# A change to a kernel

A Trainium2 kernel in raw Bass. Each change is traced through the code before it is run; then its result is given, and at the end why.

## The inputs

From the reference program:

~~~python
D_MODEL = 1024
BATCH = 1
SEQ = 256
DEPTH = 1
N_ATTN_HEADS = 8
SUB_HEAD_DIM = 64
V_HEAD_DIM = 2 * SUB_HEAD_DIM
ATTN_WIDTH = N_ATTN_HEADS * V_HEAD_DIM
ROPE_THETA = 10000.0
Q_BLOCK = 128
LAMBDA_BASE = 0.8
LAMBDA_AMP = 0.6
LAMBDA_RATE = 0.3
LRU_WIDTH = 1024
LRU_BLOCKS = 8
LRU_BLOCK_DIM = LRU_WIDTH // LRU_BLOCKS
CONV_WIDTH = 4
CONV_PAD_LEFT = (CONV_WIDTH - 1) // 2
CONV_PAD_RIGHT = CONV_WIDTH - 1 - CONV_PAD_LEFT
LRU_C = 8.0
N_DIRECTIONS = 2
N_GATED_BRANCHES = 2
PROJ_WIDTH = 3 * ATTN_WIDTH + 2 * LRU_WIDTH + N_GATED_BRANCHES * D_MODEL
SPLIT_POINTS = (ATTN_WIDTH, 2 * ATTN_WIDTH, 3 * ATTN_WIDTH,
                3 * ATTN_WIDTH + LRU_WIDTH, 3 * ATTN_WIDTH + 2 * LRU_WIDTH)
N_GROUPS = 4
EXPERTS_PER_GROUP = 4
N_EXPERTS = N_GROUPS * EXPERTS_PER_GROUP
TOP_K_IN_GROUP = 2
EXPERT_HIDDEN = 512
TOKEN_BLOCK = 128
RMS_EPS = 1e-6
DEPTH_2 = 2
HEAD_DIM = 64
N_HEADS = 4
BRANCH_WIDTH = N_HEADS * HEAD_DIM
N_BRANCHES = 4
MLA_Q_RANK = 192
MLA_V_DIM = 64
def setup_inputs(seed=0):
    out = dict(first_inputs(seed))
    for name, value in second_inputs(seed + 1).items():
        if name != "x":
            out[name + "_2"] = value
    return out
def setup_inputs(seed=0):
    import zlib
    import numpy as np
    out = dict(_drawn_inputs(seed))
    spreads = {}
    factors = {'q_norm_gain': 4.316,
     'k_norm_gain': 2.798,
     'lambda_k2': 5.161,
     'lru_ba': 8.0,
     'lru_bi': 5.261,
     'b_group_router': 4.428,
     'b_expert_router': 3.267,
     'mla_q_norm_2': 8.0,
     'mla_kv_norm_2': 8.0,
     'nsa_pos_2': 4.771,
     'nsa_b1_2': 8.0,
     'nsa_b2_2': 8.0,
     'b_merge_2': 8.0}
    for name, (base, spread) in spreads.items():
        noise = np.random.default_rng([zlib.crc32(name.encode()), seed]).standard_normal(out[name].shape)
        drawn = base * np.exp(spread * noise) if base else spread * noise
        out[name] = __import__('jax').numpy.asarray(drawn.astype(out[name].dtype))
    for name, factor in factors.items():
        out[name] = (out[name] * factor).astype(out[name].dtype)
    return out
~~~

## The kernel

This version passes the check below. Parts that the changes do not touch are left out, as marked.

~~~python
import math
from contextlib import ExitStack
import numpy as np
import concourse.bass as bass
from concourse import mybir
P = 128
SEQ = 256
NT = SEQ // P
D = 1024
NC = D // P
PROJ = 7168
HEADS = 8
# ... lines 13 to 70 left out
def two_blocks(nc, w, out, dbg=None):
# ... lines 72 to 74 left out
    with ctx:
# ... lines 76 to 99 left out
        with nc.sbuf_tensor("arena", [P, 12 * SLOT], f32) as arena:
# ... lines 101 to 139 left out
        tile_used = sem("tile_used")
# ... lines 141 to 179 left out
        a_pt = sem("a_pt")
# ... lines 181 to 207 left out
        l_copied = sem("l_copied")
# ... lines 209 to 613 left out
                last = dve.tensor_tensor(xs, xs, o, ALU.add)
            last.then_inc(x_rows, 1)
        def free_both(dve, count):
            dve.wait_ge(x_rows, count)
            for p in range(2):
                dve.nop().then_inc(block_free[p], 1)
        def keep_warm(pe, b, square, n):
            for _ in range(n):
                pe.matmul(bank(b)[:, 0:P], square, square, start=True, stop=True)
        def first_pe(pe):
            pe.wait_ge(pairs_clear, 1)
            keep_warm(pe, 7, slot(6)[:, 0:P], WARM_START)
            pe.wait_ge(par_in, 16)
            for t in range(NT):
                turn_late_pe(pe, 0, xn, t)
            keep_warm(pe, 3, slot(6)[:, 0:P], WARM_TURNED)
            first_feature_tile(pe, 0, 0, act_hi, act_lo, 0)
            pe.wait_ge(turned_lo, 4)
            for i in range(1, 4):
                feature_tile(pe, i, i // 2, i % 2, act_hi, act_lo)
            def lru_products(d):
                for c in range(NC):
                    n = d * NC + c
                    if n >= 4:
                        pe.wait_ge(lru_sig, 2 * (n - 3))
                    for m in range(2):
                        last = pe.matmul(bank(4 + c % 4)[:, m * SEQ:(m + 1) * SEQ], lru_w[:, m, n, :],
                                         fm(2)[:, c, :], start=True, stop=True)
                    last.then_inc(lru_mm, 1)
            for i in range(4, 16):
                token_tile(pe, i, i // 2, i % 2, act_hi, act_lo)
                if i == LRU_FIRST:
                    pe.wait_ge(conv_ready, 1)
                    pe.wait_ge(lru_w_in, 32)
                    lru_products(0)
                if i == LRU_SECOND:
                    lru_products(1)
            for i in range(16, FILL_FROM):
                feature_tile(pe, i, i // 2, i % 2, act_hi, act_lo)
            at = [4 * FILL_FROM]
            def fill(n):
                for _ in range(n):
                    i, k = at[0] // 4, at[0] % 4
                    if at[0] == 4 * T_LRUO:
                        pe.wait_ge(mid_lo_ready, 1)
                    a_hi, a_lo = (act_hi, act_lo) if i < T_LRUO else (mid_hi, mid_lo)
                    feature_tile(pe, i, i // 2, i % 2, a_hi, a_lo, k0=k, k1=k + 1)
                    at[0] += 1
            pe.wait_ge(lru_sig, 32)
            for z in range(2):
                pe.wait_ge(roped, z + 1)
                for b in range(4):
                    if z:
                        pe.wait_ge(qk_copied, b + 1)
                    for hh in range(2):
                        for t in range(NT):
                            last = pe.transpose(bank(4 + b)[:, hh * SEQ + t * P:hh * SEQ + (t + 1) * P],
                                                tm(10 + z)[:, t, (2 * b + hh) * P:(2 * b + hh + 1) * P], ident)
                    last.then_inc(qk_turned, 1)
                fill(FILL_TURN[z])
            def scores(g):
                hp, t = g // 2, g % 2
                if g:
                    pe.wait_ge(a_exp, 4 * g)
                else:
                    pe.wait_ge(qk_copied, 8)
                for hh in range(2):
                    for c in range(2):
                        rows = slice(c * SUB, (c + 1) * SUB)
                        last = pe.matmul(bank(4 + c)[:, hh * SEQ:(hh + 1) * SEQ],
                                         qT[rows, 2 * hp + hh, t * P:(t + 1) * P], kT[rows, 2 * hp + hh, :],
                                         start=True, stop=True)
                last.then_inc(a_scores, 1)
            scores(0)
            fill(FILL_FIRST)
            for g in range(GA):
                hp = g // 2
                p = a_probs(g)
                pt = a_probs_turned(g).rearrange("p (s k) -> p s k", s=4)
                if g + 1 < GA:
# ... lines 694 to 701 stand in the diff
                                            p[:, hh, kt * P:(kt + 1) * P], ident)
                last.then_inc(a_turned, 1)
                fill(FILL_BETWEEN)
                pe.wait_ge(a_pt, g + 1)
                if g:
                    pe.wait_ge(a_out, g)
                for hh in range(2):
                    for kt in range(NT):
                        last = pe.matmul(bank(7)[:, hh * VD:(hh + 1) * VD], pt[:, 2 * hh + kt, :],
                                         v_tm[:, kt, (2 * hp + hh) * VD:(2 * hp + hh + 1) * VD],
                                         start=(kt == 0), stop=(kt == 1))
                last.then_inc(a_pv, 1)
            left = 4 * FILL_TO - at[0]
            fill(left // 2)
            pe.wait_ge(a_out, GA)
            turn_late_pe(pe, 1, o_tm, 0)
            fill(left - left // 2 - 1)
            turn_late_pe(pe, 1, o_tm, 1)
            fill(1)
            first_feature_tile(pe, 32, 16, act_hi, act_lo, 1)
            pe.wait_ge(turned_lo, 8)
            for i in range(33, 36):
                feature_tile(pe, i, i // 2, i % 2, act_hi, act_lo)
            out_tiles(pe, T_OUT, T_OUT // 2, mid_hi, mid_lo, lambda h: pe.wait_ge(mid_lo_ready, 2 + h))
        def first_act(act):
            own = Own(act, act_own)
            roots_ready(act)
            for t in range(NT):
                act.wait_ge(x_in[t], 16)
                norm_act(act, 0, t)
            high(act, 0, parts=(0,))
            act.wait_ge(par_in, 16)
            turn_act(act, 0, act_hi, G1, (0, 1))
            high(act, 0, parts=(1,))
            turn_act(act, 0, act_hi, G1, (2, 3))
            high(act, 1)
            for m, name in enumerate(("lru_wa", "lru_wi")):
                act.dma_start(lru_w[:, m, :, :], w[name][0].rearrange("d c i o -> i (d c) o")).then_inc(lru_w_in, 16)
            def read_block(g):
                act.wait_ge(tile_used, halves_of(2 * g + 2))
                src = pair(g)
                if g < 2:
                    nc.scalar.activation(slot(0)[:, g * 1024:(g + 1) * 1024], src, ACT.Copy)\
                        .then_inc(block_free[g % 2], 1)
                elif 8 <= g < 10:
                    nc.scalar.activation(slot(1)[:, (g - 8) * 1024:(g - 7) * 1024], src, ACT.Gelu_apprx_tanh)\
                        .then_inc(block_free[g % 2], 1)
                elif g < 8:
                    if g == 6:
                        act.wait_ge(zeroed, 64)
                    dst = [tm(10), tm(11), tm(6)][(g - 2) // 2]
                    n = (g % 2) * 512
                    nc.scalar.activation(dst[:, :, n:n + 512], src.rearrange("p (t n) -> p t n", t=NT), ACT.Copy)\
                        .then_inc(block_free[g % 2], 1)
                else:
                    if g == 10:
                        act.wait_ge(y_gate_halved, 1)
                        act.wait_ge(lru_mm, 16)
                    for s in range(4):
                        c = 4 * (g - 10) + s
                        last = nc.scalar.activation(slot(8, 2)[:, c * SEQ:(c + 1) * SEQ], src[:, s * SEQ:(s + 1) * SEQ],
                                                    ACT.Tanh, bias=prm("bg", c, c + 1), scale=0.5)
                    last.then_inc(block_free[g % 2], 1)
            half = [4]
            def highs(n):
                for _ in range(n):
                    high(act, half[0] // 2, parts=(half[0] % 2,))
                    half[0] += 1
            def sigmoids(d):
                if d:
                    act.wait_ge(lru_scan, 1)
                for c in range(NC):
                    act.wait_ge(lru_mm, d * NC + c + 1)
                    for m, (dst, b) in enumerate(((r_fm, "ba"), (i_fm, "bi"))):
                        nc.scalar.activation(dst[:, c, :], bank(4 + c % 4)[:, m * SEQ:(m + 1) * SEQ], ACT.Sigmoid,
                                             bias=prm(b, d * NC + c, d * NC + c + 1)).then_inc(lru_sig, 1)
                    if c == 3:
                        highs(1)
            def qk_squares(z):
                for g in (2 + 2 * z, 3 + 2 * z):
# ... lines 782 to 859 left out
            def turned_copy(g):
# ... lines 861 to 865 left out
                nc.scalar.activation(a_probs_turned(g), bank(6), ACT.Copy).then_inc(a_pt, 1)
# ... lines 867 to 2053 left out
        NG = len(GROUPS_L)
        PREPARED = [t == 0 and kind not in ("slc", "win") for kind, t in GROUPS_L]
        ROUNDS = [t + 1 if kind != "cmp" else 1 for kind, t in GROUPS_L]
        FIRST_ROUND = [sum(ROUNDS[:g]) for g in range(NG + 1)]
        NR = FIRST_ROUND[NG]
        SCALED = [sum(ROUNDS[j] for j in range(g) if GROUPS_L[j][0] != "D") for g in range(NG + 1)]
        NS = SCALED[NG]
        WRITES = [kind not in ("cmp", "slc") for kind, t in GROUPS_L]
        OUTS = [sum(WRITES[:g]) for g in range(NG + 1)]
        NO = OUTS[NG]
# ... lines 2064 to 2102 left out
        def round_slots(kind, t, rd):
            if kind not in STACKED:
                return range(4) if t == 0 else range(2 * rd, 2 * rd + 2)
            return (0, 2, 1, 3) if t == 0 or kind == "cmp" else (rd, rd + 2)
# ... lines 2107 to 2134 left out
        def layer_pe(pe, l):
# ... lines 2136 to 2143 left out
            def evicted(g):
                pe.wait_ge(block_free[(BB + g) % 2], (BB + g) // 2 + 1 + rb)
# ... lines 2146 to 2166 left out
            def prepare(kind):
                if kind == "A":
                    filler(4)
                    evicted(1)
                elif kind == "D":
# ... lines 2172 to 2175 left out
                    evicted(4)
# ... lines 2177 to 2216 left out
                    last.then_inc(prep_pe, 1)
                    filler(G[8])
                    pe.wait_ge(prep_dve, 6 + l * 7)
                    for pos in range(CMP_BLOCK):
                        i, n, part = TB + W_CMP + pos // 16, pos % 16, slice(pos % 4 * 2 * NCP, pos % 4 * 2 * NCP + 2 * NCP)
                        if n == 0:
                            raw_landed(pe, i, r)
                        last = pe.matmul(bank(4)[part, 0:CMP_HID], cmp_blocks[:, 2 * NCP * pos:2 * NCP * (pos + 1)],
                                         raw_tile(i)[:, n * P:(n + 1) * P], start=(pos < 4), stop=(pos >= CMP_BLOCK - 4),
                                         tile_position=(0, part.start), skip_group_check=True)
                        if n == 15:
                            last.then_inc(tile_used, 2)
                    filler(G[9], 0, 2)
                    pe.wait_ge(prep_act, 9 + l * 11)
                    pe.wait_ge(fold_ready, 1)
                    pe.matmul(bank(5)[:, 0:2 * NCP], hid_tm, fold, start=True, stop=True).then_inc(prep_pe, 1)
                    filler(G[9], 2, 3)
                    pe.wait_ge(prep_act, 10 + l * 11)
                    for half in range(2):
                        pe.matmul(bank(6)[half * HD:half * HD + HD, 0:NCP], lpar("w2", 0, HD), hidT[:, 0, :],
                                  start=True, stop=True, tile_position=(0, half * HD))
                    pe.matmul(bank(7)[0:NCP, 0:HD], hidT[:, 1, :], lpar("w2", HD, 2 * HD), start=True, stop=True)\
                        .then_inc(prep_pe, 1)
                    filler(G[9], 3, 4)
                    pe.wait_ge(prep_act, 11 + l * 11)
                    pe.wait_ge(prep_dve, 7 + l * 7)
            def scores(g):
                kind, t = GROUPS_L[g]
                n = NCP if kind == "cmp" else (t + 1) * P
                at = score_bank(kind, t)
                if kind in STACKED:
                    for p in range(2):
                        for z in range(2):
                            rows, h = slice(z * HD, (z + 1) * HD), 2 * z + p
                            last = pe.matmul(at[:, h * SEQ:h * SEQ + n], queries_of(kind)[rows, p, t * P:(t + 1) * P],
                                             keys_of(kind, t, h, z), start=True, stop=True)
                    last.then_inc(l_scores, 1)
                    return
                for h in range(H2):
                    last = pe.matmul(at[:, h * SEQ:h * SEQ + n],
                                     qTs[0:rows_of(kind), h, t * P:(t + 1) * P], keys_of(kind, t, h),
                                     start=True, stop=True)
                last.then_inc(l_scores, 1)
            def branch_product(half, br, s0=0, s1=4):
                i, g = TB + branch_tile(half, br), BB + branch_block(half, br)
                if s0 == 0:
                    if half == 0:
                        pe.wait_ge(turned_lo, 4 * k + 4 + BRANCH_ORDER[br] + 1)
                    block_start(pe, g, rb)
                    half_ready(pe, i, 2 * (br % 2), r)
                for s in range(s0, s1):
                    for kc in range(2):
                        at = chunk_at(2 * (br % 2) + kc, 512).start + s * P
                        for q, (a, b) in enumerate(passes(mid_hi, mid_lo, i)):
                            last = pe.matmul(pair(g)[:, s * SEQ:(s + 1) * SEQ], b[:, at:at + P],
                                             a[:, 2 * br + kc, :], start=(kc == 0 and q == 0 and s % 2 == 0),
                                             stop=(kc == 1 and q == 2), skip_group_check=True)
                if s1 == 4:
                    last.then_inc(tile_used, 1)
            prepare("A")
            for g, (kind, t) in enumerate(GROUPS_L):
                if PREPARED[g]:
                    if kind != "A":
                        prepare(kind)
                    scores(g)
                    if kind == "D":
                        filler(11, 2, 4)
                        filler(12, 0, 2)
                        block_start(pe, BB + D_SCORES, rb)
                        scores(g + 1)
                        filler(12, 2, 4)
                for part in AHEAD[g]:
                    step(*part)
                if g + 1 < NG and not PREPARED[g + 1] and kind != "D":
                    pe.wait_ge(l_shift, g + 1 + l * NG)
                    scores(g + 1)
                if kind == "D":
                    pe.wait_ge(l_exp, g + 1 + l * NG)
                kts = 1 if kind == "cmp" else t + 1
                for rd in range(ROUNDS[g]):
# ... lines 2297 to 2304 stand in the diff
                        for kt in range(kts):
                            last = pe.transpose(bank(6)[0:keys, (hh * kts + kt) * P:(hh * kts + kt + 1) * P],
                                                probs[g % 2][:, h, kt * P:kt * P + keys], ident)
# ... lines 2308 to 2317 stand in the diff
                                h = head_at(kind, slots[n + z])
                                cols = (h // 2 * NT + t) * P
                                hh = n + z
                                opens = kind == "cmp" and t == 0 and n == 0 if kind in ("cmp", "slc", "win") else kt == 0
                                last = pe.matmul(bank(7)[z * HD:z * HD + HD, cols:cols + P], values_of(kind, kt, h),
                                                 pTs[0:keys, (hh * kts + kt) * P:(hh * kts + kt + 1) * P],
                                                 start=opens, stop=(kt == kts - 1), tile_position=(0, z * HD),
                                                 skip_group_check=True)
                    last.then_inc(l_pv, 1)
            filler(G[15])
            for half in range(2):
                for br in (2, 3):
                    branch_product(half, br)
            out_tiles(pe, TB + W_OUT, BB + B_LOUT, act_hi, act_lo, lambda h: pe.wait_ge(mid_lo_ready, 2 * l + 4 + h), r, rb,
                      (lambda: turn_rows_pe(pe, k + 2, xn, 0)) if l + 1 < LAYERS else None)
        def layer_act(act, l):
            own = Own(act, l_act_own, l * OWN_ACT)
            r, rb = l * L_TILES, l * (L_BLOCKS // 2)
            k = l * 2 + 3
            def feed(n, parts=(0, 1)):
                high(act, TB + n + ahead(n), r, parts)
            def evict(g):
                act.wait_ge(tile_used, halves_of(TB + 2 * g + 2, r))
                src, c0 = pair(BB + g).rearrange("p (t n) -> p t n", t=NT), 0
                for at, n in COLUMN_BLOCKS[g]:
                    last = nc.scalar.activation(proj[:, :, at:at + n], src[:, :, c0:c0 + n], ACT.Copy)
                    c0 += n
                last.then_inc(block_free[(BB + g) % 2], 1)
            def evict_features(g, scales):
                act.wait_ge(tile_used, halves_of(TB + 2 * g + 2, r))
                at = COLUMN_BLOCKS[g][0][0]
                for z, scale in enumerate(scales):
                    last = nc.scalar.activation(by_features(at + z * SEQ),
                                                pair(BB + g)[:, z * 512:z * 512 + 512].rearrange("p (c t) -> p c t", c=2),
                                                ACT.Copy, scale=scale)
                last.then_inc(block_free[(BB + g) % 2], 1)
            def evicted(g):
                act.wait_ge(block_free[(BB + g) % 2], (BB + g) // 2 + 1 + rb)
            def half_tanh(br):
                nc.scalar.activation(y_all[:, br, :].rearrange("p (c t) -> p c t", c=2), raw_gate(br), ACT.Tanh, scale=0.5)\
                    .then_inc(gates_ready, 1)
            def evict_gates(b):
                g = BB + gate_block(b)
                act.wait_ge(tile_used, halves_of(TB + gate_tile(2 * b + 1) + 1, r))
                for s in range(4):
                    c = 4 * b + s
                    last = nc.scalar.activation(gates[:, c * SEQ:(c + 1) * SEQ], pair(g)[:, s * SEQ:(s + 1) * SEQ],
                                                ACT.Tanh, bias=lpar("bm", c, c + 1), scale=0.5)
                last.then_inc(block_free[g % 2], 1)
            def feed_gate(n):
                feed(gate_tile(n), (0,) if n == 11 else (0, 1))
                if n % 2:
                    evict_gates(n // 2)
                if n == 11:
                    feed(gate_tile(n), (1,))
            roots_ready(act)
            act.wait_ge(x_rows, 3 + 2 * l)
            norm_act(act, l + 2, 0)
            if l:
                high(act, TB + 1, r)
            act.wait_ge(layer_par_in, 16 + l * 16)
            turn_rows_act(act, k, act_hi, NGAIN, 0)
            act.wait_ge(x_rows, 4 + 2 * l)
            norm_act(act, l + 2, 1)
            high(act, TB + 2, r)
            turn_rows_act(act, k, act_hi, NGAIN, 1)
            def take_queries(kind, n, b=4):
                act.wait_ge(prep_pe, n + l * 6)
                w_ = rows_of(kind)
                return nc.scalar.activation(qTs[0:w_, :, :], bank(b, 2)[0:w_, :].rearrange("p (h t) -> p h t", h=4),
                                            ACT.Copy, scale=float(w_) ** -0.5)
            def squares():
                for n, (at, w_) in enumerate(((BCQ, MQ), (BCKV, MKV))):
                    for t in range(NT):
                        last = nc.scalar.activation(slot(11)[:, 0:w_], proj[:, t, at:at + w_], ACT.Square,
                                                    accum_out=m_ss[:, 2 * n + t:2 * n + t + 1])
                        if (n, t) != (1, 1):
                            own.done(last)
                            own.wait()
                last.then_inc(prep_act, 1)
# ... lines 2398 to 2409 left out
            def prepare(kind):
                if kind == "D":
# ... lines 2412 to 2414 left out
                    evicted(3)
# ... lines 2416 to 2481 left out
            def copies(g, rd):
                m = FIRST_ROUND[g] + rd
                act.wait_ge(l_turned, m + 1 + l * NR)
                if m:
                    act.wait_ge(l_pv, m + l * NR)
                keys = NCP if GROUPS_L[g][0] == "cmp" else P
                nc.scalar.activation(pTs[0:keys, :], bank(6)[0:keys, :], ACT.Copy).then_inc(l_copied, 1)
# ... lines 2489 to 2496 left out
            evicted(2)
# ... lines 2498 to 2509 left out
            evicted(5)
# ... lines 2511 to 2580 left out
        def layer_dve(dve, l):
# ... lines 2582 to 2741 left out
            def scale(g, kind, t):
# ... lines 2743 to 2750 left out
                for rd in range(2):
                    part = slice(rd, 4, 2) if kind in STACKED else slice(2 * rd, 2 * rd + 2)
                    dve.tensor_tensor(p[:, part, :], p[:, part, :], bc(factor[:, part], [P, 2, n]), ALU.mult)\
                        .then_inc(l_norm, 1)
            def output(g, kind, t):
# ... lines 2756 to 2761 left out
                dve.wait_ge(l_pv, FIRST_ROUND[g + 1] + l * NR)
                dve.tensor_tensor(y, by_chunk(bank(7)), y, ALU.mult).then_inc(l_out, 1)
            def begin(g, steps=(0, 1)):
                if g >= 2:
                    dve.wait_ge(l_turned, FIRST_ROUND[g - 1] + l * NR)
# ... lines 2767 to 3138 left out
    arrays.update(params=pack(inputs), masks=masks(), cmp_masks=cmp_masks(),
                  final_gain=np.tile(np.asarray(inputs["final_norm_g_2"]).reshape(1, -1), (P, 1)))
# ... lines 3141 to 3146 left out
~~~

## The check

Each version is built for the chip and then run in the instruction-level simulator with its race detector on. The run must end, and the outputs must be finite and agree with the reference within bounds. A version can fail by a data race, a semaphore race, a deadlock, NaN or inf, wrong values, a read of memory that it has not written, or a refusal by the build. The simulator fills memory that was never written with NaN and refuses most reads of bytes that still belong to an earlier tile. The race detector takes semaphore waits and drains, with what follows from them, as order. Queue order serves between TensorE's matmuls and transposes, except in the row-tile case below; on another engine it does not order a compute instruction's write after an earlier compute instruction's read, whatever the distance. It also counts as data races, when nothing orders them, two engines on one PSUM bank and 32-partition quadrant, reads included; two matmuls from different row tiles of one tiling mode into one bank and quadrant; and two Pool instructions in which different Q7 cores both read or both write the same 16 partitions, the cores being counted from each operand's start partition. A wait on an engine's compute instruction covers its earlier compute instructions. Most reads of SBUF or PSUM bytes last written under another tensor's name are refused, padding included.

## Change 1, to the kernel above

~~~diff
--- before.py
+++ after.py
@@ -694,8 +694,6 @@
                     scores(g + 1)
                 fill(FILL_AHEAD)
                 pe.wait_ge(a_diff, g + 1)
-                if g:
-                    pe.wait_ge(a_pt, g)
                 for hh in range(2):
                     for kt in range(NT):
                         last = pe.transpose(bank(6)[:, (2 * hh + kt) * P:(2 * hh + kt + 1) * P],
@@ -2297,8 +2295,6 @@
                     m = FIRST_ROUND[g] + rd
                     keys = NCP if kind == "cmp" else P
                     slots = round_slots(kind, t, rd)
-                    if m:
-                        pe.wait_ge(l_copied, m + l * NR)
                     if kind != "D":
                         pe.wait_ge(l_norm, SCALED[g] + rd + 1 + l * NS)
                     for hh, h in enumerate(slots):
@@ -2308,10 +2304,10 @@
                     last.then_inc(l_turned, 1)
                     step(*BETWEEN[g][rd])
                     pe.wait_ge(l_copied, m + 1 + l * NR)
-                    if rd == 0:
+                    if rd == 0 and (OUTS[g] > OUTS[g - 1] if g else l):
                         pe.wait_ge(l_out, OUTS[g] + l * NO)
-                        if g == 0:
-                            evicted(2)
+                    if g == 0:
+                        evicted(2)
                     for n in range(0, len(slots), 2):
                         for kt in range(kts):
                             for z in range(2):
~~~

### Trace

1. The diff, hunk by hunk.
   - Hunk 1, `first_pe`: drops `if g: pe.wait_ge(a_pt, g)` before the transposes into `bank(6)`.
   - Hunk 2, `layer_pe`: drops `if m: pe.wait_ge(l_copied, m + l * NR)` before the transposes into `bank(6)`.
   - Hunk 3, `layer_pe`: the wait on `l_out` now needs `rd == 0 and (OUTS[g] > OUTS[g - 1] if g else l)`, and `if g == 0: evicted(2)` moves out of the `rd == 0` branch. It guards the `bank(7)` products.
   - No operand, shape, buffer or increment changes.

2. Hunk 1, the hazard. ACT reads `bank(6)` in `nc.scalar.activation(a_probs_turned(g), bank(6), ACT.Copy).then_inc(a_pt, 1)`. TensorE overwrites the bank at trip g+1. Can the transposes of trip g start before the copy of g-1 has finished?
   - g=0: the old code had no wait either.
   - g=1: trip 0 ran `pe.wait_ge(a_pt, g + 1)`, so `a_pt >= 1`, before its products. The dropped wait asked for 1.
   - g=5: trip 4 waited for 5, and the dropped wait asked for 5.
   - g=GA-1: trip GA-2 waited for GA-1, the same number.
   The kept wait comes earlier in the same TensorE stream and is unconditional in the loop, so the dropped one could never block. The increment sits on the activation itself, and the Trainium skill's PSUM page says that an engine-attached update fires on completion. The read is over.

3. Does the dropped wait also cover the `pt` reads or the products into `bank(7)`? Those keep `pe.wait_ge(a_pt, g + 1)` and `pe.wait_ge(a_out, g)`. The probabilities that the transposes read are ordered by `pe.wait_ge(a_diff, g + 1)`, which stays. The score banks have their own `a_exp` wait in `scores`.

4. Hunk 2, the same question for `l_copied`. The round number is `m = FIRST_ROUND[g] + rd`, and `FIRST_ROUND` adds up `ROUNDS`, so m rises by exactly one each round, across groups too.
   - m=0, l=0: no wait before, none now.
   - m=1: round 0 ran `pe.wait_ge(l_copied, m + 1 + l * NR)` with value 1, and the dropped wait asked for 1.
   - A middle round, m=4, l=1: round 3 waited for 4+NR, and the dropped value is 4+NR.
   - m=NR-1: round NR-2 waited for NR-1+l*NR, equal again.
   - m=0, l=1: the old guard `if m` skipped it as well; the last round of layer 0 had already waited for NR.
   The kept wait lies outside every `if`, so each round runs it.

5. Between two rounds, `prepare(kind)` can write `bank(6)`, as in `pe.matmul(bank(6)[half * HD:half * HD + HD, 0:NCP], ...)`. Did the dropped wait order the reader of that? Its value was already met before `prepare` ran, so it ordered nothing newer. The printed cmp part ends with `prep_act` 11 and `prep_dve` 7, which are untouched. Other prepare lines are left out, and the diff does not touch them.

6. Hunk 3, g>=1. `OUTS[g] = sum(WRITES[:g])`, so the wait is skipped exactly when `WRITES[g - 1]` is false, that is, after a cmp or slc group. Is the skipped count already held?
   - Suppose groups j, j+1, j+2 are cmp, cmp, slc with `OUTS[j]=n`. Then `OUTS[j+1]=OUTS[j+2]=n`. The old waits at j+1 and j+2 asked for n+l*NO again.
   - Going back, group j waited for n if its predecessor writes, or the value carries from an earlier group with the same count.
   - If the chain reaches g=0, the count is `l * NO`, handled next.
   - After a writing group the count rises and the wait is emitted with its old value.
   So every DVE read of `bank(7)` at `dve.tensor_tensor(y, by_chunk(bank(7)), y, ALU.mult).then_inc(l_out, 1)` stays ordered as before.

7. g=0. For l=0 the old wait asked for `l_out >= 0`, always true, and is dropped. For l=1 the condition is 1, so `l_out >= NO` is still waited. `OUTS[g - 1]` is not evaluated at g=0, so no index wraps.

8. `evicted(2)` now runs on each round of group 0. The code calls `scores(g)` for group 0 only under `PREPARED[g]`, which needs t == 0, and `ROUNDS` is then 1. It runs once at rd=0, in front of the same products. A second run would only repeat a satisfied wait. The name is a local function of `layer_pe`.

9. Could fewer waits create a deadlock or a semaphore race? Nothing was added to wait on, no increment moved, and each removed wait repeats a value that TensorE's stream has already waited for, or asks for 0. `l_copied` still gates on `l_turned` and `l_pv` in `copies`, in the same order.

10. Weighing. All removed waits repeat values that the same stream has already waited for, or ask for 0. The riskiest access is the transpose into `bank(6)` at round m against ACT's copy of round m-1; `pe.wait_ge(l_copied, m + 1 + l * NR)` in the previous round closes it. The forecast is a pass.

Verdict before the run: it passes the check (chance of passing: 97 in 100).

### Result

The version passed the check. It also gave the right result on a Trainium2 chip.

## Why change 1 passed

A near version failed with a data race:

~~~text
RaceCondition: Single-core race (core 0)
READ(arena) without proper synchronization with prior op WRITE(arena) which is Activation instruction #484, but this READ is only synchronized with Activation instructions through #483.
Prior Instruction I-12324 : ACT Activation wait:S[tile_used]>=284 out=[dt.float32@arena_set+512:[[24576, 128], [3564, 2], [1, 512]]] in=[dt.float32@psum_set:[[4096, 128], [1, 1024]], 0, 1, 0] func=ActivationFunctionType.Copy  update:S[block_free0]++1
[cut]
~~~

From that version to this one:

~~~diff
--- before.py
+++ after.py
@@ -2307,6 +2307,6 @@
                     if rd == 0 and (OUTS[g] > OUTS[g - 1] if g else l):
                         pe.wait_ge(l_out, OUTS[g] + l * NO)
-                        if g == 0:
-                            evicted(2)
+                    if g == 0:
+                        evicted(2)
                     for n in range(0, len(slots), 2):
                         for kt in range(kts):
~~~

Every removed wait asks for a count that TensorE's stream has already waited for, except the `l_out` wait of group 0 in layer 0, which asks for 0. For `bank(6)`, round m-1 waits for `l_copied` at m + l * NR, exactly what the dropped line asked for; in `first_pe`, `a_pt` at g repeats likewise. Skipped `l_out` counts equal an earlier group's.

The fragile place is `evicted(2)`. At g=0 the new condition is `l`, so in layer 0 the branch is not taken. The `l_out` wait loses nothing there, since it asked for 0. But `evicted(2)` waits for `block_free`, which no `l_out` count replaces. The separate `if g == 0:` keeps it in both layers, before the `bank(7)` products.

The near version has it inside the branch, so layer 0 skips it. Its message names an ACT copy from two PSUM banks into `arena`, 512 columns for each of 2 row tiles, with `update:S[block_free0]++1`. That matches `evict`, which copies a block into `proj` and signals `block_free`. The reader was synchronized only through the Activation instruction before it. The reader is not named; likely it is the layer 0 product that reads `values_of(kind, kt, h)`. The deciding rule comes from code and message: another engine's read needs a wait that covers the write.

The trace in hindsight. Step 8 decided it, with steps 2, 4 and 6 for the repeated counts. Recounted: round 3 in layer 1 waits for 3 + 1 + NR = 4 + NR, which is what m=4 asked for; the last round of layer 0 waits for NR; group 0 has `ROUNDS` of 1 because t is 0. Step 8 kept `evicted(2)` before the products but did not spell out that the nested form would lose it at l=0, and step 10 ranked `bank(6)` as riskiest; the near run points to `evicted(2)`. Step 5 left unprinted `prepare` lines open; the passing run settles these for the checker, and the correct result on the chip agrees.

To carry over. When a repeated wait is made conditional, check every other wait nested in the same branch on its own semaphore, at the first group of each layer. A wait may go if the semaphore only rises and an earlier wait on the same engine and semaphore already reached its count, or if that count is 0.
